# A change to a kernel

A Trainium2 kernel in Tile. Each change is traced through the code before it is run; then its result is given, and at the end why.

## The inputs

From the reference program:

~~~python
D_MODEL = 1024
BATCH = 1
SEQ = 256
DEPTH = 1
MEM_LEN = 256
EPS = 1e-6
LRU_WIDTH = 512
LRU_BLOCKS = 8
LRU_BLOCK = LRU_WIDTH // LRU_BLOCKS
CONV_WIDTH = 4
LRU_C = 8.0
MLA_HEADS = 8
QK_NOPE = 64
QK_ROPE = 32
QK_HEAD = QK_NOPE + QK_ROPE
V_DIM = 64
Q_LORA = 256
KV_LORA = 128
MLA_WIDTH = MLA_HEADS * V_DIM
ROPE_THETA = 10000.0
Q_BLOCK = 128
MIX_WIDTH = LRU_WIDTH + MLA_WIDTH
OFF_Y = LRU_WIDTH
OFF_CQ = 2 * LRU_WIDTH
OFF_CKV = OFF_CQ + Q_LORA
OFF_KR = OFF_CKV + KV_LORA
IN_COLS = OFF_KR + QK_ROPE
MEM_HEADS = 4
MEM_HEAD_DIM = 128
MEM_WIDTH = MEM_HEADS * MEM_HEAD_DIM
D_FF = 2816
FFN_CONV = 3
DEPTH_2 = 2
HEAD_DIM = 64
N_ATTN_HEADS = D_MODEL // HEAD_DIM
N_DIFF_HEADS = N_ATTN_HEADS // 4
DIL_GROUPS = ((128, 1), (512, 4), (2048, 16))
HEADS_PER_DIL = (N_ATTN_HEADS - N_DIFF_HEADS) // len(DIL_GROUPS)
N_DIL_HEADS = HEADS_PER_DIL * len(DIL_GROUPS)
DIL_WIDTH = N_DIL_HEADS * HEAD_DIM
DIFF_QK_DIM = HEAD_DIM // 2
DIFF_V_WIDTH = N_DIFF_HEADS * HEAD_DIM
def setup_inputs(seed=0):
    out = dict(first_inputs(seed))
    for name, value in second_inputs(seed + 1).items():
        if name != "x":
            out[name + "_2"] = value
    return out
def setup_inputs(seed=0):
    import zlib
    import numpy as np
    out = dict(_drawn_inputs(seed))
    spreads = {}
    factors = {'lru_b_a': 8.0,
     'lru_b_i': 8.0,
     'mem_attn_norm': 6.776,
     'mem_norm': 3.802,
     'mem_q_norm': 3.429,
     'mem_k_norm': 3.421,
     'ffn_conv_b': 3.707,
     'attn_norm_2': 2.848,
     'dil_q_gain_2': 8.0,
     'dil_k_gain_2': 8.0,
     'diff_q_gain_2': 8.0,
     'diff_k_gain_2': 5.434,
     'diff_lambda_q2_2': 6.539,
     'diff_lambda_k2_2': 2.824,
     'diff_out_gain_2': 24.886,
     'hgrn_norm_2': 33.785,
     'hgrn_out_gain_2': 109.476,
     'ffn_norm_2': 8.0,
     'moe_norm_2': 7.232}
    for name, (base, spread) in spreads.items():
        noise = np.random.default_rng([zlib.crc32(name.encode()), seed]).standard_normal(out[name].shape)
        drawn = base * np.exp(spread * noise) if base else spread * noise
        out[name] = __import__('jax').numpy.asarray(drawn.astype(out[name].dtype))
    for name, factor in factors.items():
        out[name] = (out[name] * factor).astype(out[name].dtype)
    return out
~~~

## The kernel

This version passes the check below. Parts that the changes do not touch are left out, as marked.

~~~python
from contextlib import ExitStack
import re
import numpy as np
import concourse.bass as bass
import concourse.tile as tile
from concourse import mybir
from concourse._compat import with_exitstack
F32 = mybir.dt.float32
F32R = mybir.dt.float32r
I32 = mybir.dt.int32
AF = mybir.ActivationFunctionType
ALU = mybir.AluOpType
AX = mybir.AxisListType
P = 128
T = 256
D = 1024
KD = D // P
# ... lines 18 to 38 left out
    at, out = 0, {}
    for name, w in widths:
        out[name] = (at, w)
        at += w
    return out, at
_PP = [
    ("attn_norm", 8), ("conv_w", 32), ("conv_b", 8), ("b_a", 8), ("b_i", 8), ("lam", 8),
    ("qa", 2), ("kva", 1), ("lru_on", 4), ("mem_attn_norm", 8), ("mem_norm", 8), ("memq", 1),
    ("ffn_norm", 8), ("fcw", 132), ("fcb", 44), ("attn_norm_2", 8), ("dilq", 1), ("dilk", 1),
    ("diffq", 1), ("diffk", 1), ("diffo", 1), ("ffn_norm_2", 8), ("hgrn_norm", 8), ("lb", 16),
    ("hgo", 1), ("mlaq", 32), ("mlak", 32), ("mlaqn", 1), ("mlakn", 1), ("mlao", 4), ("memk", 1), ("lams", 128),
    ("wr", 64), ("moe_g", 8),
]
_PPO, _PPN = _offsets(_PP)
_PP1 = _PPO["lru_on"][0]
_CC = [
    ("ident", 128), ("blk64", 128), ("blk32", 128), ("blkc64", 2), ("blkc32", 4), ("inv", 16),
    ("tri", 128), ("hmask", 128), ("reset", 256), ("iota1", 128), ("tri8", 64),
# ... lines 57 to 65 stand in the diff
s7 t6 ho1 t7 m2 ho9 o6 o7 | ho5 ho12 ho13 m3 ho14 ho2 sv ho6 sg ho10 ho3 a0 ho7 ho11 sv n0 a1 n1 x0 a2 ho15 n2 a3
pm x1 lg0 h0 x2 x3 h1 lg1 lg2 n3 lg3 h2 h3 tabm l0 rk l1 pl l2 ps sg oh l3 ga0 ga1 ga2 ga3"""
ORDER2 = """q0 q0 q0 k0 q3 n k0 q0 q3 lam sp q3 k0 k3 k3 k0 q3 k1 k3 k3 s3 s0 k1 k1 s1 q1 f0 k1 q1 s2 f1 q1 k2 s12 f2 k2 s13 q1
f3 k2 q2 f12 s14 q2 s15 f13 v0 s4 q2 s5 k2 f14 v0 s6 v1 q2 f4 v1 s7 s10 f6 s9 s8 v2 s11 f5 v2 f15 v3 v3 f11 vo0 f9
sh f8 f7 vo1 w13 f10 w15 w9 w12 w10 w14 w8 w11 w1 w0 w2 w6 w7 d0 w4 w5 d1 md0 w3 md1 g0 g1 g3 mq0 mr0 mr1 g2 mq1 O3
O1 O0 O2"""
OTHER = """af1 af2 af3 af4 af7 cv01 cv30 kT10 ka0 ka1 km1 kr0 kr1 me0 me1 me2 me3 mf0 qT00 qT04 qT10 qb1 va0 vm1"""
@with_exitstack
def tile_net(ctx, tc, A, out):
    nc = tc.nc
    V, S, G, PE = nc.vector, nc.scalar, nc.gpsimd, nc.tensor
    cpool = ctx.enter_context(tc.tile_pool(name="cst", bufs=1))
    rpool = ctx.enter_context(tc.tile_pool(name="res", bufs=1))
    wpool = ctx.enter_context(tc.tile_pool(name="wts", bufs=1))
    psum = ctx.enter_context(tc.tile_pool(name="psum", bufs=4, space=bass.MemoryType.PSUM))
    uid = [0]
    def nm(s):
        uid[0] += 1
        return f"{s}_{uid[0]}"
    def bank(tag="mm"):
        return psum.tile([P, 512], F32, tag=tag, name=nm(tag))
    xT = rpool.tile([P, KD, T], F32, tag="xT", name="xT")
    xin = A["xT"].rearrange("p (k t) -> p k t", k=KD)
# ... lines 89 to 91 left out
    def pv(name):
        o, w = _PPO[name]
        return pp[:, o:o + w]
# ... lines 95 to 97 left out
    ident = cv("ident")
# ... lines 99 to 129 left out
    def split(raw, hi, lo, eng=V):
        S.copy(hi, raw)
        eng.tensor_tensor(lo, raw, hi.bitcast(F32), op=ALU.subtract)
# ... lines 133 to 140 left out
        pool, tags, bufs = spot
        return [pool.tile([P, width], dtype, tag=t, bufs=bufs, name=nm(t)) for t in tags]
    def fetch(ap):
        raw, = place("raw", UC, F32)
# ... lines 145 to 148 left out
        raw = fetch(ap) if raw is None else raw
# ... lines 150 to 156 left out
    def mm3(o, w, wsl, x, xsl, start, stop):
        wh, wl = w
        xh, xl = x
        PE.matmul(o, lhsT=wh[wsl], rhs=xh[xsl], start=start, stop=False, skip_group_check=True)
        PE.matmul(o, lhsT=wl[wsl], rhs=xh[xsl], start=False, stop=False, skip_group_check=True)
        PE.matmul(o, lhsT=wh[wsl], rhs=xl[xsl], start=False, stop=stop, skip_group_check=True)
    def rsq(o, i, scale=1.0, post=None):
        act(o, i, AF.Ln, bias=eps, scale=scale)
        act(o, o, AF.Exp, scale=-0.5)
    def rsqrt(o, i, tmp, scale=1.0, t2=None):
# ... lines 167 to 171 left out
        V.tensor_scalar(x, i, scale, EPS, op0=ALU.mult, op1=ALU.add)
        V.tensor_scalar(o.bitcast(I32), x.bitcast(I32), 1, None, op0=ALU.logical_shift_right)
# ... lines 174 to 178 left out
    def spread(pool, r, tag="dg"):
        dg = pool.tile([P, 4, P] if tag == "pT" else [P, 2, P], F32, tag=tag, bufs=1 if tag == "dg" else 2, name=nm("dg"))
        o = bank()
        for t in range(2):
            V.tensor_scalar(dg[:, t, :], ident, r[:, t:t + 1], None, op0=ALU.mult)
# ... lines 184 to 192 left out
    def scaled(o, i, g, key, eng):
        if pick(key, eng) is S:
            S.activation(o, i, AF.Identity, scale=g)
        else:
            V.tensor_scalar(o, i, g, None, op0=ALU.mult)
    def flip(dst, srcs, rows, eng):
        b = bank()
        for j, s in enumerate(srcs):
            PE.transpose(b[:rows, j * P:(j + 1) * P], s, ident)
# ... lines 202 to 207 left out
    def squares(pool, src, tag="a8"):
        sq = pool.tile([P, KD, T], F32, tag=tag, name=nm("sq"))
        for k in range(0, KD, 2):
            S.activation(sq[:, k:k + 2, :], src[:, k:k + 2, :], AF.Square)
# ... lines 212 to 224 left out
    def gained(pool, src, gain, nb=KD, tag="a8"):
        hi = pool.tile([P, nb, T], F32R, tag=tag if tag == "a8" else "xgh", name=nm("xgh"))
        lo = pool.tile([P, nb, T], F32R, tag=tag if tag == "a8" else "xgl", name=nm("xgl"))
        for k in range(nb):
            S.activation(hi[:, k, :], src[:, k, :], AF.Identity, scale=gain[:, k:k + 1])
# ... lines 230 to 232 left out
    def proj(w, x, o):
        for k in range(KD):
            c = k * P
            mm3(o, w, (slice(None), slice(c, c + P)), x, (slice(None), k, slice(None)),
                k == 0, k == KD - 1)
# ... lines 238 to 241 left out
    def proj2_part(w, x, o, j, part, late=4):
        for k in (range(KD - late), range(KD - late, KD))[part]:
            mm3(o[:, j * T:(j + 1) * T], w[j], (slice(None), slice(k * P, (k + 1) * P)), x,
                (slice(None), k, slice(None)), k == 0 and j == 0, k == KD - 1)
# ... lines 246 to 250 left out
    def proj_k(w, x, k, acc, first, last):
        for f in range(8):
            c = f * P
            mm3(acc[f // 2][:, (f % 2) * T:(f % 2 + 1) * T], w, (slice(None), slice(c, c + P)),
                x, (slice(None), k, slice(None)), first and f % 2 == 0, last)
    def finish(w, xs, acc):
        for i in range(4):
            for j in range(2):
                x, k = xs[j]
                for f in (2 * i, 2 * i + 1):
                    c = f * P
                    mm3(acc[i][:, (f % 2) * T:(f % 2 + 1) * T], w[j], (slice(None), slice(c, c + P)),
# ... lines 263 to 268 left out
    px = ctx.enter_context(tc.tile_pool(name="px", bufs=1))
    S1 = ExitStack()
    pa = S1.enter_context(tc.tile_pool(name="pa", bufs=7))
# ... lines 272 to 277 left out
    xg = gained(px, xT, pv("attn_norm"), tag="xg")
    st = pa.tile([P, 96], F32, name="st", bufs=1)
    def pair(u, x, raw=None):
# ... lines 281 to 288 left out
    _, xr0 = pair(A["w_in"][1], xg, raw0)
# ... lines 290 to 294 left out
    _, xr1 = pair(A["w_in"][2], xg)
# ... lines 296 to 308 left out
    V.tensor_scalar(trn, trn, MAGIC, None, op0=ALU.add)
# ... lines 310 to 319 left out
    S.activation(z, pv("lam"), AF.Abs)
    act(z, z, AF.Exp, scale=-1.0)
    V.tensor_scalar(z2, z, 2.0, None, op0=ALU.add)
    V.reciprocal(z2, z2)
    V.tensor_tensor(z, z, z2, op=ALU.mult)
    V.tensor_tensor(z2, z, z, op=ALU.mult)
    V.tensor_scalar(sp, z2, 1.0 / 17, 1.0 / 15, op0=ALU.mult, op1=ALU.add)
    for d in (13, 11, 9, 7, 5, 3, 1):
        V.tensor_tensor(sp, sp, z2, op=ALU.mult)
        V.tensor_scalar(sp, sp, 1.0 / d, None, op0=ALU.add)
    V.scalar_tensor_tensor(sp, sp, 2.0, z, op0=ALU.mult, op1=ALU.mult)
    V.tensor_scalar(z, pv("lam"), -1.0, 0.0, op0=ALU.mult, op1=ALU.max)
    V.tensor_tensor(sp, sp, z, op=ALU.add)
    pos4, neg4 = lamp[:, 1, :], lamp[:, 2, :]
    V.tensor_scalar(pos4, sp, 4.0, None, op0=ALU.mult)
    V.tensor_scalar(neg4, sp, -4.0, None, op0=ALU.mult)
    hba, hbi = st[:, 64:72], st[:, 72:80]
    V.tensor_scalar(hba, pv("b_a"), 0.5, None, op0=ALU.mult)
    V.tensor_scalar(hbi, pv("b_i"), 0.5, None, op0=ALU.mult)
# ... lines 339 to 341 left out
    proj(w[0], xg, cqb[:, 0:T])
# ... lines 343 to 346 left out
    proj(w[1], xg, cqb[:, T:2 * T])
    sqc = pa.tile([P, 3, T], F32, tag="b3", bufs=5, name="sqc")
    S.activation(sqc[:, 0:2, :], cqp3, AF.Square)
    cq = pa.tile([P, 3, T], F32, tag="b3", bufs=5, name="cq")
    for b in range(2):
        S.activation(cq[:, b, :], cqp3[:, b, :], AF.Identity, scale=pv("qa")[:, b:b + 1])
# ... lines 353 to 359 left out
    def conv(b):
        for d in range(2):
            cw = lambda k: pv("conv_w")[:, (d * 4 + k) * 4 + b:(d * 4 + k) * 4 + b + 1]
            o, o0 = xc[:, b, d, :], 3 * d
            if pick(f"cv{b}{d}", S) is S:
                S.activation(o, xr[:, b, o0:o0 + T], AF.Identity, bias=pv("conv_b")[:, d * 4 + b:d * 4 + b + 1], scale=cw(0))
            else:
                V.tensor_scalar(o, xr[:, b, o0:o0 + T], cw(0), pv("conv_b")[:, d * 4 + b:d * 4 + b + 1],
# ... lines 368 to 370 left out
    def gate(b):
# ... lines 372 to 376 left out
        for d in range(2):
            c = d * 4 + b
            act(ga[:, b, d, :], gb[0][:, d * T:(d + 1) * T], AF.Tanh, bias=hba[:, c:c + 1], scale=0.5)
            act(gi[:, b, d, :], gb[1][:, d * T:(d + 1) * T], AF.Tanh, bias=hbi[:, c:c + 1], scale=0.5)
        for d in range(2):
            c = d * 4 + b
            act(la[:, b, d, :], ga[:, b, d, :], AF.Tanh, bias=pos4[:, c:c + 1], scale=pos4[:, c:c + 1])
# ... lines 384 to 387 left out
    def latent(t):
        tok = slice(t * P, (t + 1) * P)
        qn = pa.tile([P, 8, 96], F32, tag="b3", bufs=5, name=nm("qn"))
        kn = pa.tile([P, 8, 96], F32, tag="b3", bufs=5, name=nm("kn"))
        scr = pa.tile([P, 768], F32, tag="b3", bufs=5, name=nm("scr"))
# ... lines 393 to 395 left out
        for o, c0, n in ((qa, 0, 512), (qb, 512, 256)):
            for k in range(2):
                PE.matmul(o[:, :n], lhsT=cq[:, k, tok], rhs=uw["q"][:, k * 768 + c0:k * 768 + c0 + n],
# ... lines 399 to 403 left out
        for o, c0 in ((ka, 0), (va, 512)):
            PE.matmul(o, lhsT=cq[:, 2, tok], rhs=uw["kv"][:, c0:c0 + 512], start=True, stop=True)
        scaled(kn[:, :, 0:64], ka.rearrange("p (h d) -> p h d", h=8), scl[:, 2 + t:3 + t], f"ka{t}", S)
        scaled(vn[:, t, :], va, scl[:, 2 + t:3 + t], f"va{t}", S)
        S.activation(scr, qf, AF.Square)
        V.tensor_reduce(hs[:, t, 3, :], scr.rearrange("p (h d) -> p h d", h=8), axis=AX.X, op=ALU.add)
        k64 = scr[:, 0:512].rearrange("p (h d) -> p h d", h=8)
        S.activation(k64, kn[:, :, 0:64], AF.Square)
# ... lines 412 to 419 left out
        V.tensor_tensor(qn[:, :, 64:96], qn[:, :, 64:96], pv("mlaq")[:, None, :].to_broadcast([P, 8, 32]), op=ALU.mult)
# ... lines 421 to 428 left out
        V.tensor_tensor(kr[:, t, :], kr[:, t, :], pv("mlak"), op=ALU.mult)
        r1 = scr[:, 512:576].rearrange("p (a d) -> p a d", a=4)
        V.tensor_tensor(r1[:, 0], kr[:, t, 0:16], cs[:, t, 0, :], op=ALU.mult)
        V.tensor_tensor(r1[:, 1], kr[:, t, 16:32], cs[:, t, 1, :], op=ALU.mult)
        V.tensor_tensor(r1[:, 2], kr[:, t, 0:16], cs[:, t, 1, :], op=ALU.mult)
        V.tensor_tensor(r1[:, 3], kr[:, t, 16:32], cs[:, t, 0, :], op=ALU.mult)
        V.tensor_tensor(kr[:, t, 0:16], r1[:, 0], r1[:, 1], op=ALU.subtract)
        V.tensor_tensor(kr[:, t, 16:32], r1[:, 2], r1[:, 3], op=ALU.add)
# ... lines 437 to 441 left out
    V.tensor_tensor(gqk, pv("mlaqn"), pv("mlakn"), op=ALU.mult)
    qT = pa.tile([96, 8, T], F32, tag="a8", name="qT")
    kT = pa.tile([96, 8, T], F32, tag="a8", name="kT")
    def qk_flips(t):
        tok = slice(t * P, (t + 1) * P)
        for h in range(0, 8, 4):
            b = bank()
            for j in range(4):
                PE.transpose(b[:96, j * P:(j + 1) * P], kns[t][:, h + j, :], ident)
            scaled(kT[:, h:h + 4, tok], b[:96].rearrange("p (n t) -> p n t", n=4), gqk[:96], f"kT{t}{h}", S)
            flip(qT[:, h:h + 4, tok], [qns[t][:, h + j, :] for j in range(4)], 96, pick(f"qT{t}{h}", V))
    rx2 = st[:, 2:4]
    scl, scs_ = st[:, 4:8], st[:, 8:12]
    kr = pa.tile([P, 2, 32], F32, name="kr", bufs=1)
    uw = {}
    def gelu(i):
        y = pair(A["w_in"][3 + i], xg)[1]
# ... lines 459 to 477 stand in the diff
        small2 = bank("acc")
        for t in range(2):
            for k in range(2):
                PE.matmul(small2[:, t:t + 1], lhsT=sqc[:, k, t * P:(t + 1) * P], rhs=ones[:, 0:1],
                          start=k == 0, stop=k == 1)
        for t in range(2):
            PE.matmul(small2[:, 2 + t:3 + t], lhsT=sqc[:, 2, t * P:(t + 1) * P], rhs=ones[:, 0:1],
                      start=True, stop=True)
        V.tensor_tensor(rx2, rx, rx, op=ALU.mult)
        V.scalar_tensor_tensor(scs_[:, 0:2], small2[:, 0:2], 1.0 / 256, rx2, op0=ALU.mult, op1=ALU.mult)
        V.scalar_tensor_tensor(scs_[:, 2:4], small2[:, 2:4], 1.0 / 128, rx2, op0=ALU.mult, op1=ALU.mult)
        rsqrt(scl, scs_, st[:, 84:92])
        V.tensor_tensor(scl[:, 0:2], scl[:, 0:2], rx, op=ALU.mult)
        V.tensor_tensor(scl[:, 2:4], scl[:, 2:4], rx, op=ALU.mult)
    def low_weights():
# ... lines 493 to 496 left out
    def mem_part(what, u):
        if u == 0:
            mkv[what] = [bank("acc") for _ in range(2)]
        w = unit(A["w_mem_kv"][2 * what + u])
        for i in range(4):
            k = 4 * u + i
            for t in range(2):
                mm3(mkv[what][t], mp["mg"], (slice(None), k, slice(t * P, (t + 1) * P)), w[i // 2],
                    (slice(None), slice(i % 2 * 512, (i % 2 + 1) * 512)), k == 0, k == KD - 1)
    def mem_mean():
        small3 = bank()
        mean_tok(small3, mp["sqm"])
        rsqrt(rm, small3[:, 0:2], st[:, 40:44])
    vm = pa.tile([P, 2, 512], F32, tag="b4", bufs=4, name="vm")
    kTm = pa.tile([P, 4, T], F32, tag="b4", bufs=4, name="kTm")
    hm = pa.tile([P, 2, 2, 4], F32, name="hm", bufs=1)
    kms = []
    def mem_keys():
        for t in range(2):
            km = pa.tile([P, 512], F32, tag="om", bufs=2, name=nm("km"))
            ks = pa.tile([P, 768], F32, tag="b3", bufs=5, name=nm("ks"))
            kms.append(km)
            scaled(km, mkv[0][t], rm[:, t:t + 1], f"km{t}", S)
            S.activation(ks[:, 0:512], km, AF.Square)
            V.tensor_reduce(hm[:, 1, t, :], ks[:, 0:512].rearrange("p (h d) -> p h d", h=4), axis=AX.X, op=ALU.add)
            rsqrt(hm[:, 0, t, :], hm[:, 1, t, :], st[:, 44 + 8 * t:52 + 8 * t], 1.0 / 128)
            V.tensor_tensor(km.rearrange("p (h d) -> p h d", h=4), km.rearrange("p (h d) -> p h d", h=4),
                            hm[:, 0, t, :][:, :, None].to_broadcast([P, 4, P]), op=ALU.mult)
    def mem_flips():
        for t in range(2):
            b = bank()
            for h in range(4):
                PE.transpose(b[:, h * P:(h + 1) * P], kms[t][:, h * P:(h + 1) * P], ident)
            scaled(kTm[:, :, t * P:(t + 1) * P], b.rearrange("p (n t) -> p n t", n=4), pv("memk"), f"km{t}", S)
    memT = px.tile([P, KD, T], F32, tag="xgh", name="memT")
    nc.sync.dma_start(memT, A["memT"].rearrange("p (k t) -> p k t", k=KD))
    hsum = pa.tile([P, 4, T], F32, tag="b4", bufs=4, name="hsum")
    def recur(b):
        lb_ = pa.tile([P, 2, T], F32, tag="lb", bufs=1, name=nm("lb"))
        act(lb_, la[:, b], AF.Ln, bias=two1, scale=2.0)
        act(la[:, b], la[:, b], AF.Ln, bias=tiny, scale=4.0)
        for d in range(2):
            c = d * 4 + b
            act(ga[:, b, d, :], ga[:, b, d, :], AF.Exp, bias=neg4[:, c:c + 1], scale=neg4[:, c:c + 1])
        V.tensor_tensor(la[:, b], la[:, b], lb_, op=ALU.subtract)
        act(la[:, b], la[:, b], AF.Exp, bias=lhalf, scale=0.5)
# ... lines 543 to 548 left out
    mixh = pa.tile([P, KD, T], F32R, tag="a8", name="mixh")
    mixl = pa.tile([P, KD, T], F32R, tag="a8", name="mixl")
    pes, pTs, obs, oms = {}, {}, {}, {}
    def a_scores(i):
        t, h = i // 4, i % 4 * 2
        tok = slice(t * P, (t + 1) * P)
        s3 = bank().rearrange("p (h k) -> p h k", h=2)
        for j in range(2):
            PE.matmul(s3[:, j, :], lhsT=qT[:, h + j, tok], rhs=kT[:, h + j, :], start=True, stop=True)
        V.tensor_reduce(sm[:, t, 0, h:h + 2], s3, axis=AX.X, op=ALU.max)
# ... lines 559 to 561 left out
        for j in range(2):
            act(pe[:, j, :], s3[:, j, :], AF.Exp, bias=sm[:, t, 1, h + j:h + j + 1],
                scale=hs[:, t, 0, h + j:h + j + 1], accum_out=sm[:, t, 2, h + j:h + j + 1])
# ... lines 565 to 578 left out
    def a_norm(t):
        om = pa.tile([P, 512], F32, tag="om", bufs=2, name=nm("om"))
        scr = pa.tile([P, 768], F32, tag="b3", bufs=5, name=nm("scr"))
        oms[t] = om
        V.reciprocal(sm[:, t, 2, :], sm[:, t, 2, :])
        V.tensor_tensor(om.rearrange("p (h d) -> p h d", h=8), obs[t].rearrange("p (h d) -> p h d", h=8),
                        sm[:, t, 2, :][:, :, None].to_broadcast([P, 8, 64]), op=ALU.mult)
        S.activation(scr[:, 0:512], om, AF.Square, accum_out=st[:, 14 + t:15 + t])
        rsqrt(st[:, 12 + t:13 + t], st[:, 14 + t:15 + t], st[:, 80 + 2 * t:82 + 2 * t], 1.0 / 512)
        scaled(om, om, st[:, 12 + t:13 + t], f"om{t}", V)
    def a_out(t):
        tok = slice(t * P, (t + 1) * P)
        b = bank()
        for j in range(4):
            PE.transpose(b[:, j * P:(j + 1) * P], oms[t][:, j * P:(j + 1) * P], ident)
        for j in range(4):
            g1 = pv("mlao")[:, j:j + 1]
            src = b[:, j * P:(j + 1) * P]
            S.activation(mixh[:, 4 + j, tok], src, AF.Identity, scale=g1)
            V.scalar_tensor_tensor(mixl[:, 4 + j, tok], src, g1, mixh[:, 4 + j, tok].bitcast(F32),
                                   op0=ALU.mult, op1=ALU.subtract)
    def l_out():
        sq = pa.tile([P, 4, T], F32, tag="a8", name="sql")
        S.activation(sq, hsum, AF.Square)
# ... lines 603 to 605 left out
        for k in range(4):
            g1 = pv("lru_on")[:, k:k + 1]
            V.tensor_tensor(hsum[:, k, :], hsum[:, k, :], rl, op=ALU.mult)
            S.activation(mixh[:, k, :], hsum[:, k, :], AF.Identity, scale=g1)
            V.scalar_tensor_tensor(mixl[:, k, :], hsum[:, k, :], g1, mixh[:, k, :].bitcast(F32), op0=ALU.mult,
                                   op1=ALU.subtract)
    def mem_in():
        mp["mg"] = gained(pa, memT, pv("mem_norm"))
# ... lines 614 to 632 left out
    def m_in():
        dq["xg"] = gained(px, xT, pv("mem_attn_norm"), tag="xg")
        dq["sqq"] = pa.tile([P, 4, T], F32, tag="a8", name="sqq")
    def m_proj(hp):
        b = bank()
        qb[hp] = b.rearrange("p (b t) -> p b t", b=2)
        proj2(unit(A["w_mem_q"][hp]), dq["xg"], b)
# ... lines 640 to 645 left out
        V.tensor_tensor(ry2, ry, ry, op=ALU.mult)
    def m_query(hp):
        h2 = slice(2 * hp, 2 * hp + 2)
        scaled(qTm[:, h2, :], qb[hp], pv("memq"), f"qm{hp}", S)
        S.activation(dq["sqq"][:, h2, :], qb[hp], AF.Square)
# ... lines 651 to 663 left out
    def m_scores(h):
        s3 = bank().rearrange("p (t k) -> p t k", t=2)
        for t in range(2):
            PE.matmul(s3[:, t, :], lhsT=qTm[:, h, t * P:(t + 1) * P], rhs=kTm[:, h, :], start=True, stop=True)
        V.tensor_reduce(ss[:, 1, h, :], s3, axis=AX.X, op=ALU.max)
        return s3
    def m_exp(h, s3):
# ... lines 671 to 673 left out
        for t in range(2):
            act(pe[:, t, :], s3[:, t, :], AF.Exp, bias=ss[:, 2, h, t:t + 1],
                scale=ss[:, 0, h, t:t + 1], accum_out=ss[:, 3, h, t:t + 1])
# ... lines 677 to 686 left out
    def m_weigh(hp):
# ... lines 688 to 692 left out
                          rhs=mpT[h][:, k].rearrange("p t q -> p (t q)"), start=k == 0, stop=k == 1)
        oh = pa.tile([P, 2, T], F32R, tag="om", bufs=2, name=nm("oh"))
        ol = pa.tile([P, 2, T], F32R, tag="pe", bufs=3, name=nm("ol"))
        split(b.rearrange("p (b t) -> p b t", b=2), oh, ol)
        return oh, ol
    def m_out(hp, o, acc):
        w = unit(A["w_mem_o"][hp])
        if not acc:
            acc.extend(bank("acc") for _ in range(4))
        if hp:
            finish(w, [(o, 0), (o, 1)], acc)
            return
        for j in range(2):
            proj_k(w[j], o, j, acc, j == 0, False)
    macc = []
# ... lines 708 to 714 stand in the diff
                 K=lambda u: mem_part(0, u), V=lambda u: mem_part(1, u), memk=mem_keys, memf=mem_flips, aout=a_out,
                 lout=l_out, W=w_out, min=m_in, msq=m_sq, mmean=m_mean, Q=m_proj, mq=m_query, msc=lambda h: sc.__setitem__(h, m_scores(h)),
                 msl=m_scale, me=lambda h: m_exp(h, sc[h]), mv=m_values, mf=m_flip,
                 mw=lambda hp: mo.__setitem__(hp, m_weigh(hp)), mo=lambda hp: m_out(hp, mo[hp], macc))
    for step in ORDER.split():
        m = re.match(r"([a-zA-Z]+)(\d*)$", step)
        steps[m[1]](*([int(m[2])] if m[2] else []))
    add_out(macc)
    S1.close()
    def ffn(pool, wgu, wdn, gain, cell):
        xg = gained(px, xT, gain, tag="xg")
        sq = squares(pool, xT)
        acc = [bank("acc") for _ in range(4)]
        hs, prods = {}, {}
        stf = pool.tile([P, 8], F32, name="stf", bufs=1)
# ... lines 730 to 738 left out
        for i in range(NB_FF + LAG + 1):
            if i < NB_FF:
                w = unit(wgu[i])
                prods[i] = b = bank()
                if i == 0:
                    proj2(w, xg, b)
                else:
                    proj(w[0], xg, b[:, 0:T])
# ... lines 747 to 751 left out
                if i:
                    proj(w[1], xg, b[:, T:2 * T])
# ... lines 754 to 762 left out
    with tc.tile_pool(name="pf", bufs=1) as pf, tc.manual_schedule(engines={PE.engine}):
        def conv_cell(gu, b3, r, i):
            gs = pf.tile([P, 2, T], F32, tag="gs", bufs=2, name=nm("gs"))
            V.tensor_tensor(gs, b3, r[:, None, :].to_broadcast([P, 2, T]), op=ALU.mult)
            for j in range(2):
                f = j * NB_FF + i
                cw = lambda k: pv("fcw")[:, k * 44 + f:k * 44 + f + 1]
                src = gs[:, j, :]
                S.activation(gu[:, j, :], src, AF.Identity, bias=pv("fcb")[:, f:f + 1], scale=cw(1))
                V.scalar_tensor_tensor(gu[:, j, 1:T], src[:, 0:T - 1], cw(0), gu[:, j, 1:T], op0=ALU.mult, op1=ALU.add)
                V.scalar_tensor_tensor(gu[:, j, 0:T - 1], src[:, 1:T], cw(2), gu[:, j, 0:T - 1], op0=ALU.mult, op1=ALU.add)
        ffn(pf, A["w_ffn"], A["w_ffd"], pv("ffn_norm"), conv_cell)
    S2 = ExitStack()
    pb = S2.enter_context(tc.tile_pool(name="pb", bufs=4))
# ... lines 777 to 779 left out
    xg = gained(px, xT, pv("attn_norm_2"), tag="xg")
# ... lines 781 to 784 left out
    for i in range(2):
        V.scalar_tensor_tensor(la4[:, i, :], pv("lams")[:, i * 64:i * 64 + 32], 1.0,
                               pv("lams")[:, i * 64 + 32:i * 64 + 64], op0=ALU.mult, op1=ALU.mult,
# ... lines 788 to 795 left out
    def k_unit(i, rows=None):
# ... lines 797 to 799 left out
        gain, blk = (pv("dilk"), cv("blk64")) if i < 3 else (pv("diffk"), cv("blk32"))
        sk = pb.tile([P, 2, T], F32, tag="sk", bufs=2, name=nm("sk"))
        yield lambda: proj(w[0], xg, b[:, 0:T])
        yield lambda: proj(w[1], xg, b[:, T:2 * T])
        def evac():
            V.tensor_tensor(dst, b.rearrange("p (b t) -> p b t", b=2), rx2b(), op=ALU.mult)
            S.activation(sk, dst, AF.Square)
# ... lines 807 to 813 left out
    def q_unit(i):
        w = unit(A["w_qk"][i if i < 3 else 6])
        b = bank()
        b3 = b.rearrange("p (b t) -> p b t", b=2)
        gain, n, blk, d = (pv("dilq"), 2, cv("blkc64"), 64) if i < 3 else (pv("diffq"), 4, cv("blkc32"), 32)
        sk = pb.tile([P, 2, T], F32, tag="sk", bufs=2, name=nm("sk"))
        for part in range(2):
            if i == 0:
                yield lambda: [proj2_part(w, xg, b, j, part) for j in range(2)]
            else:
                yield lambda: proj(w[part], xg, b[:, part * T:(part + 1) * T])
        def evac():
            S.activation(sk, b3, AF.Square)
            S.activation(qT2[:, 2 * i:2 * i + 2, :], b3, AF.Identity, scale=gain)
# ... lines 828 to 843 left out
    def v_unit(u):
# ... lines 845 to 847 left out
        def tile_k(j):
            k = 2 * u + j
            for t in range(2):
                for c in range(2):
                    mm3(vb[2 * t + c], xg, (slice(None), k, slice(t * P, (t + 1) * P)), w[j],
                        (slice(None), slice(c * 512, (c + 1) * 512)), k == 0, k == KD - 1)
# ... lines 854 to 868 left out
    def head_scores(h):
        if h < 12:
            r0 = (h % 2) * 64
            probs[h] = scores(qT2[:, h // 2, :], kT2[:, h // 2, :], slice(r0, r0 + 64), h, h)
# ... lines 873 to 875 left out
        for i in range(2):
            r0 = (h % 2) * 64 + i * 32
            ss_.append(scores(qT2[:, 6 + h // 2, :], kT2[:, 6 + h // 2, :], slice(r0, r0 + 32),
# ... lines 879 to 882 left out
        for t, (a, e) in enumerate(SPAN):
            S.activation(ss_[0][:, a:e], ss_[0][:, a:e], AF.Identity, scale=ls[:, 2, t, c:c + 1])
# ... lines 885 to 896 left out
        V.tensor_tensor(rx2, r, r, op=ALU.mult)
# ... lines 898 to 901 left out
        V.tensor_scalar(nlam, nlam, LAM_INIT, None, op0=ALU.subtract)
    v2 = pb.tile([P, 2, D], F32, tag="a8", name="v2")
    def v_out(t):
        S.activation(v2[:, t, 0:512], vb[2 * t], AF.Identity, scale=rx[:, t:t + 1])
# ... lines 906 to 924 left out
        V.tensor_tensor(wgt, wgt, lse, op=ALU.mult)
# ... lines 926 to 937 left out
    def diff_norm(t):
# ... lines 939 to 943 left out
        S.activation(sd, o2[:, 768:D], AF.Square)
# ... lines 945 to 954 left out
    def mix(c, f0, n, gain=None):
        if not mixed:
            mixed.extend(pb.tile([P, KD, T], F32R, tag="a8", name=nm("mix")) for _ in range(2))
        tok = slice(c * P, (c + 1) * P)
        b = bank()
        for j in range(n):
            PE.transpose(b[:, j * P:(j + 1) * P], o2s[c][:, (f0 + j) * P:(f0 + j + 1) * P], ident)
        b3 = b.rearrange("p (n t) -> p n t", n=4)[:, 0:n]
        h, l = (m[:, f0:f0 + n, tok] for m in mixed)
        if gain is None:
            split(b3, h, l)
        else:
            S.activation(h, b3, AF.Identity, scale=gain)
            V.scalar_tensor_tensor(l, b3, gain, h.bitcast(F32), op0=ALU.mult, op1=ALU.subtract)
# ... lines 969 to 984 left out
    steps = dict(n=l_norm, lam=l_lam, sp=lambda: spr.__setitem__("x", spread(pb, rx)),
# ... lines 986 to 988 left out
                 md=lambda t: mix(t, 6, 2, pv("diffo")), O=a_out)
    for step in ORDER2.split():
        m = re.match(r"([a-zA-Z]+)(\d*)$", step)
        steps[m[1]](*([int(m[2])] if m[2] else []))
    add_out(a_acc)
    S2.close()
    with tc.tile_pool(name="pf2", bufs=1) as pf, tc.manual_schedule(engines={PE.engine}):
        def plain_cell(gu, b3, r, i):
            V.tensor_tensor(gu, b3, r[:, None, :].to_broadcast([P, 2, T]), op=ALU.mult)
        ffn(pf, A["w_ffn2"], A["w_ffd2"], pv("ffn_norm_2"), plain_cell)
# ... lines 999 to 1004 left out
    pc = SP.enter_context(tc.tile_pool(name="pc", bufs=1))
    S3.enter_context(tc.manual_schedule(engines={PE.engine}))
    xg = gained(px, xT, pv("hgrn_norm"), tag="xg")
# ... lines 1008 to 1017 left out
    def tmp(tag, bufs=2):
# ... lines 1019 to 1024 left out
    def q_unit(u, b3):
        q2 = qs[u]
        V.tensor_tensor(q2, b3, rx2b(), op=ALU.mult)
# ... lines 1028 to 1031 left out
    V.tensor_tensor(pv("wr").rearrange("p (k e) -> p k e", k=KD), pv("wr").rearrange("p (k e) -> p k e", k=KD),
                    pv("moe_g")[:, :, None].to_broadcast([P, KD, NE]), op=ALU.mult)
    lb0, lb1 = pv("lb")[:, 0:8], pv("lb")[:, 8:16]
# ... lines 1035 to 1038 left out
        V.tensor_tensor(mx, lb0, lb1, op=ALU.max)
        V.tensor_tensor(l0, lb0, mx, op=ALU.subtract)
        V.tensor_tensor(l1, lb1, mx, op=ALU.subtract)
        act(lsum, l0, AF.Exp)
        act(e1_, l1, AF.Exp)
        V.tensor_tensor(lsum, lsum, e1_, op=ALU.add)
        act(lsum, lsum, AF.Ln)
        V.tensor_tensor(l0, l0, lsum, op=ALU.subtract)
        V.tensor_tensor(l1, l1, lsum, op=ALU.subtract)
        V.tensor_tensor(cdif, l0, l1, op=ALU.subtract)
    dec = pc.tile([P, KD, 4], F32, name="dec", bufs=1)
    def f_unit(u, b3):
        fl, ta, tb = tmp("fl"), tmp("ta"), tmp("tb")
        lsn[u], bc[u] = two("lsn"), two("bc")
        V.tensor_tensor(fl, b3, rx2b(), op=ALU.mult)
        S.activation(ta, fl, AF.Abs)
        act(ta, ta, AF.Exp, scale=-1.0)
        act(ta, ta, AF.Ln, bias=one1)
        V.scalar_tensor_tensor(ta, fl, 0.0, ta, op0=ALU.min, op1=ALU.subtract)
# ... lines 1058 to 1062 left out
        act(tb, tb, AF.Exp, scale=-1.0)
        act(tb, tb, AF.Ln, bias=one1)
        V.tensor_tensor(ta, ta, tb, op=ALU.add)
# ... lines 1066 to 1068 left out
    def g_unit(u, b3):
        s2 = sg[u]
        ta = tmp("ta")
        V.scalar_tensor_tensor(s2, b3, -1.0, rx2b(), op0=ALU.mult, op1=ALU.mult)
        S.activation(ta, s2, AF.Abs)
        act(ta, ta, AF.Exp, scale=-1.0)
        act(ta, ta, AF.Ln, bias=one1)
        V.scalar_tensor_tensor(s2, s2, 0.0, ta, op0=ALU.max, op1=ALU.add)
# ... lines 1077 to 1098 left out
        V.tensor_tensor(qa, qa, q_, op=ALU.mult)
# ... lines 1100 to 1106 left out
    def h_scores(h):
        dm, qi, qa, ka, hb = hd[h]
        scb = bank()
        for c in range(4):
            r0, s0 = (c % 2) * 64, c * 64
            PE.matmul(scb[r0:r0 + 32, s0:s0 + 64], lhsT=ka[:, s0:s0 + 32], rhs=qa[:, s0:s0 + 64],
                      start=True, stop=True)
            PE.matmul(scb[r0 + 32:r0 + 64, s0 + 32:s0 + 64], lhsT=ka[:, s0 + 32:s0 + 64], rhs=hb[:, c, :],
                      start=True, stop=True)
        for p in range(2):
            PE.transpose(scb[:, 256 + p * P:256 + (p + 1) * P], dm[:, p * P:(p + 1) * P], ident)
# ... lines 1118 to 1152 left out
    def h_square(hp, obk):
        so = sqo[hp] = tmp("fl")
        S.activation(so, obk.rearrange("p (b t) -> p b t", b=2), AF.Square)
    def h_norm(hp, obk, n=2):
# ... lines 1157 to 1159 left out
        PE.matmul(mb_, lhsT=ones, rhs=sqo[hp].rearrange("p b t -> p (b t)"), start=True, stop=True)
# ... lines 1161 to 1163 left out
        for j in ways:
            act(ro[:, j], m3[:, j], AF.Ln, bias=eps, scale=1.0 / 128)
            V.scalar_tensor_tensor(ro[:, j], ro[:, j], 0.5, sg[hp][:, j], op0=ALU.mult, op1=ALU.add)
        for j in ways:
            o = og[:, 2 * hp + j.start:2 * hp + j.stop, :]
            act(ro[:, j], ro[:, j], AF.Exp, scale=-1.0)
            V.scalar_tensor_tensor(o, o3[:, j], pv("hgo"), ro[:, j], op0=ALU.mult, op1=ALU.mult)
# ... lines 1171 to 1173 left out
    def v_unit(u):
# ... lines 1175 to 1177 left out
        for j in range(2):
            k = 2 * u + j
            for t in range(2):
                for c in range(2):
                    mm3(vb[2 * t + c], xg, (slice(None), k, slice(t * P, (t + 1) * P)), w[j],
                        (slice(None), slice(c * 512, (c + 1) * 512)), k == 0, k == KD - 1)
            yield
    def v_out(t):
        S.activation(vi[:, t, 0:512], vb[2 * t], AF.Identity, scale=rx[:, t:t + 1])
        V.tensor_scalar(vi[:, t, 512:D], vb[2 * t + 1], rx[:, t:t + 1], None, op0=ALU.mult)
    def x_flip(n):
        t, half = n // 2, n % 2
        b = bank()
        for j in range(4):
            PE.transpose(b[:, j * P:(j + 1) * P], xT[:, half * 4 + j, t * P:(t + 1) * P], ident)
        S.copy(xtok[:, t, half * 512:(half + 1) * 512], b)
    hacc = {}
    def ho(t, c, u, w):
        if u == 0:
            hacc[t, c] = bank("acc")
        for j in range(2):
            mm3(hacc[t, c], (oh[u], ol[u]), (slice(None), j, slice(t * P, (t + 1) * P)), w[j],
# ... lines 1200 to 1214 left out
    def project(n):
        b3s[n] = pair(A["w_hqf"][n] if n < 8 else A["w_hg"][n - 8], xg)
# ... lines 1217 to 1221 left out
    steps = dict(p=project, n=lambda: norms(st3, sq), sp=lambda: spr.__setitem__("x", spread(pc, rx, "kt")),
# ... lines 1223 to 1225 left out
    for step in ORDER3.split("|")[0].split():
        m = re.match(r"([a-zA-Z]+)(\d*)$", step)
        steps[m[1]](*([int(m[2])] if m[2] else []))
# ... lines 1229 to 1249 left out
    steps = []
    for i in range(NE * NG + 1):
        if i < NE * NG:
            steps.append(("G", *seq[i], i))
        if i:
            steps.append(("D", *seq[i - 1], i - 1))
    uses = [(q, j, n) for what, q, j, i in steps for n in ((0, 1) if what == "G" else (2,))]
# ... lines 1257 to 1268 left out
    raws, parts, spent, held = [], [], set(), {}
# ... lines 1270 to 1297 left out
    xt = px.tile([P, KD, T], F32, tag="xgl", bufs=1, name="xt")
# ... lines 1299 to 1308 left out
    def quarter_norm(n):
        t, c = quarters[n]
        S.activation(bank(), xtok[:, t, c * 512:(c + 1) * 512], AF.Square, accum_out=qsum[:, n:n + 1])
# ... lines 1312 to 1332 left out
    moe_g = pv("moe_g")
    def token_high(n):
        t, c = quarters[n]
        cols = slice(c * 512, (c + 1) * 512)
        S.activation(uh[:, t, cols], xtok[:, t, cols], AF.Identity, scale=ru[:, t:t + 1])
# ... lines 1338 to 1342 left out
    wr = pv("wr").rearrange("p (k e) -> p k e", k=KD)
    banks = {}
    def logits(n):
# ... lines 1346 to 1348 left out
        for k in range(4 * c, 4 * c + 4):
            PE.matmul(banks["l"][:, t * 8:t * 8 + 8], lhsT=xt[:, k, t * P:(t + 1) * P], rhs=wr[:, k, :],
                      start=k == 0, stop=k == KD - 1)
    L = rank = s1 = s2 = sel = gate = pos1 = tmp2 = pl = posr = gater = None
    def ranks():
        nonlocal L, rank, s1, s2, sel, gate, pos1, tmp2, pl, posr, gater
        L, rank, s1, s2, sel, gate, pos1, tmp2, pl, posr, gater = (rt[:, i] for i in range(11))
# ... lines 1356 to 1358 left out
        V.tensor_tensor(cmp, other, own, op=ALU.is_gt)
        V.tensor_tensor(ceq, other, own, op=ALU.is_ge)
        V.copy_predicated(cmp, cv("tri8").bitcast(I32).rearrange("p (a b) -> p a b", a=8)[:, None].to_broadcast([P, 2, 8, 8]),
                          ceq)
        V.tensor_reduce(rank, cmp, axis=AX.X, op=ALU.add)
        V.tensor_scalar(sel, rank, 2.0, None, op0=ALU.is_lt)
# ... lines 1365 to 1379 left out
        V.tensor_tensor(c1, other, own, op=ALU.is_gt)
        V.tensor_tensor(c2, other, own, op=ALU.is_ge)
# ... lines 1382 to 1388 left out
        V.tensor_reduce(o, c1, axis=AX.X, op=ALU.add)
# ... lines 1390 to 1400 left out
    def order_gates():
        for t in range(2):
            V.tensor_copy(gater[:, t, 0:1], gate[:, t, 0:1])
            by_rank(gater[:, t, 1:8], gate[:, t, 1:8])
# ... lines 1405 to 1410 left out
        V.tensor_reduce(cnt, left, axis=AX.X, op=ALU.max)
# ... lines 1412 to 1421 left out
    v1, v2_, w1, w2 = (st4[:, 8 + 2 * i:10 + 2 * i] for i in range(4))
    def gates():
        V.tensor_scalar(s1, rank, 0.0, None, op0=ALU.is_equal)
        V.tensor_scalar(s2, rank, 1.0, None, op0=ALU.is_equal)
        V.tensor_tensor(tmp2, s1, L, op=ALU.mult)
        V.tensor_reduce(v1, tmp2, axis=AX.X, op=ALU.add)
        V.tensor_tensor(tmp2, s2, L, op=ALU.mult)
        V.tensor_reduce(v2_, tmp2, axis=AX.X, op=ALU.add)
        V.tensor_tensor(v2_, v2_, v1, op=ALU.subtract)
        V.tensor_tensor(v2_, v2_, ru, op=ALU.mult)
# ... lines 1432 to 1434 left out
        V.tensor_scalar(w1, v2_, 1.0, None, op0=ALU.add)
        V.reciprocal(w1, w1)
        V.tensor_tensor(w2, w1, v2_, op=ALU.mult)
        V.tensor_tensor(gate, s1, w1[:, :, None].to_broadcast([P, 2, 8]), op=ALU.mult)
        V.tensor_tensor(tmp2, s2, w2[:, :, None].to_broadcast([P, 2, 8]), op=ALU.mult)
        V.tensor_tensor(gate, gate, tmp2, op=ALU.add)
    def one_back(key, ranks_):
        b = bank()
        n = len(ranks_)
        for j in range(n):
            for t in range(2):
                c = (2 * j + t) * P
                PE.transpose(b[:, c:c + P], oneh[key][:, t, j, :].bitcast(F32), ident)
# ... lines 1448 to 1459 left out
    def gather(p, fp, js=(0, 1)):
        js = [j for j in js if j < len(TOGETHER[p])]
        qs_ = [TOGETHER[p][j] for j in js]
        if fp == 0:
            for q in qs_:
                if not wide(q):
                    if not narrow_x:
                        narrow_x.append(px.tile([P, 2, KD, P], F32, tag="xgl", bufs=1, name="xs"))
                elif q % 2:
                    gx[q] = [ptk.tile([P, 1024], F32R, tag=t, bufs=1, name=nm("xg" + t)).rearrange("p (k s) -> p k s", k=KD)
                             for t in ("hi", "lo")]
                else:
                    x = px.tile([P, 2, KD, P], F32R, tag="xgh", bufs=1, name=nm("xgh"))
# ... lines 1473 to 1486 left out
        for f in o:
            g = moe_g[:, f:f + 1]
            for i, q in enumerate(qs_):
                w = o[f][:, i * P:(i + 1) * P]
                if wide(q):
                    xh, xl = gx[q]
                    S.activation(xh[:, f, :], w, AF.Identity, scale=g)
                    V.scalar_tensor_tensor(xl[:, f, :], w, g, xh[:, f, :].bitcast(F32), op0=ALU.mult, op1=ALU.subtract)
                else:
                    S.activation(narrow_x[0][:, q % 2, f, :], w, AF.Identity, scale=g)
    tail = dict(o=heads_out, ho=ho_part, m=lambda hp: h_norm(hp, obs[hp], 1), sv=split_next, sg=lambda: split_next(G),
# ... lines 1498 to 1512 left out
    def flip_h(i):
        b = bank()
        h = hb.pop(i)
        if wide(seq[i][0]):
            for n in range(2):
                PE.transpose(b[:, n * P:(n + 1) * P], h[:, n * P:(n + 1) * P], ident)
# ... lines 1519 to 1521 left out
        else:
            PE.transpose(b[:, 0:P], h, ident)
# ... lines 1524 to 1526 left out
    def scatter(q):
# ... lines 1528 to 1530 left out
        for c in range(2):
            S.activation(yh[:, c, :], yb[q][c], AF.Identity, scale=g)
# ... lines 1533 to 1537 left out
        PE.matmul(b, lhsT=back[q][:, t * P:(t + 1) * P], rhs=yh[:, c, :], start=True, stop=False)
        PE.matmul(b, lhsT=back[q][:, t * P:(t + 1) * P], rhs=yl[:, c, :], start=False, stop=True)
# ... lines 1540 to 1565 left out
    def step_wide(what, q, j, i):
        if what == "G":
            b = bank()
            for n in range(4):
                w = piece()
                for c in range(2):
                    mm3(b, gx[q], (slice(None), 2 * n + c, slice(None)), w,
# ... lines 1573 to 1584 left out
        else:
            hT = hTs.pop(i)
            for n in range(2):
                w = piece()
                for c in range(2):
                    mm3(yb[q][c], hT, (slice(None), n, slice(None)), w, (slice(None), slice(c * 512, (c + 1) * 512)),
# ... lines 1591 to 1619 left out
    for what, q, j, i in steps:
# ... lines 1621 to 1641 left out
    def expert_rest(r, e):
        xg = px.tile([P, KD, P], F32, tag="xgh", bufs=1, name=nm("rx"))
        for fp in range(2):
# ... lines 1645 to 1653 left out
            for j in range(4):
                f = 4 * fp + j
                V.tensor_scalar(xg[:, f, :], b[:, j * P:(j + 1) * P], moe_g[:, f:f + 1], None, op0=ALU.mult)
        yb = [bank("acc") for _ in range(2)]
        for j in range(NG):
            b = bank()
            for half in range(2):
                w = fetch(A["w_moe"][e, j, half])
                for k in range(4):
                    PE.matmul(b, lhsT=xg[:, half * 4 + k, :], rhs=w[:, k * 512:(k + 1) * 512],
# ... lines 1664 to 1668 left out
            for i in range(2):
                PE.transpose(b[:, i * P:(i + 1) * P], h[:, i * P:(i + 1) * P], ident)
# ... lines 1671 to 1678 left out
        for c in range(2):
            S.activation(y[:, c, :], yb[c], AF.Identity, scale=gsl[:, r:r + 1])
# ... lines 1681 to 1718 left out
def _ffn(gate, up, down):
    return np.concatenate([_lay_a(gate, 1), _lay_a(up, 1)], axis=2), _lay_k(down, 2)
def _consts():
# ... lines 1722 to 1724 left out
    parts["ident"] = np.eye(P)
# ... lines 1726 to 1756 left out
def lay(x):
# ... lines 1758 to 1760 left out
    o["xT"] = np.ascontiguousarray(x["x"][0].T.reshape(KD, P, T).transpose(1, 0, 2)).reshape(P, KD * T)
    o["memT"] = np.ascontiguousarray(x["mem"][0].T.reshape(KD, P, T).transpose(1, 0, 2)).reshape(P, KD * T)
    o["pos"] = np.ascontiguousarray(x["positions"].reshape(2, P).T)
    p = {
        "attn_norm": _colsT(x["attn_norm"]), "conv_w": _colsT(x["lru_conv_w"]),
        "conv_b": _colsT(x["lru_conv_b"]), "b_a": _colsT(x["lru_b_a"]), "b_i": _colsT(x["lru_b_i"]),
        "lam": _colsT(x["lru_lambda"]), "qa": _colsT(x["q_a_norm"]), "kva": _colsT(x["kv_a_norm"]),
# ... lines 1768 to 1777 left out
        "memk": _colsT(x["mem_k_norm"]), "moe_g": _colsT(x["moe_norm_2"]),
        "lams": np.concatenate([_bc(x["diff_lambda_q1_2"]), _bc(x["diff_lambda_k1_2"]),
                                _bc(x["diff_lambda_q2_2"]), _bc(x["diff_lambda_k2_2"])], axis=1),
        "wr": x["moe_w_router_2"][0].reshape(KD, P, NE).transpose(1, 0, 2).reshape(P, KD * NE),
# ... lines 1782 to 1836 left out
~~~

## The check

Each version is built for the chip and then run in the instruction-level simulator with its race detector on. The run must end, and the outputs must be finite and agree with the reference within bounds. A version can fail by a data race, a semaphore race, a deadlock, NaN or inf, wrong values, a read of memory that it has not written, or a refusal by the build. The simulator fills memory that was never written with NaN and refuses most reads of bytes that still belong to an earlier tile. Tile gives a tile its slot at its first write; tiles of one tag take their slots in the order in which the code first writes them, while other ready work may be reordered; a deadlock over slots is found when the kernel is built. The race detector takes semaphore waits and drains, with what follows from them, as order. Queue order serves between TensorE's matmuls and transposes, except in the row-tile case below; on another engine it does not order a compute instruction's write after an earlier compute instruction's read, whatever the distance. It also counts as data races, when nothing orders them, two engines on one PSUM bank and 32-partition quadrant, reads included; two matmuls from different row tiles of one tiling mode into one bank and quadrant; and two Pool instructions in which different Q7 cores both read or both write the same 16 partitions, the cores being counted from each operand's start partition. A wait on an engine's compute instruction covers its earlier compute instructions. Most reads of SBUF or PSUM bytes last written under another tensor's name are refused, padding included.

## Change 1, to the kernel above

~~~diff
--- before.py
+++ after.py
@@ -57,9 +57,9 @@
     ("iota64", 128),
 ]
 _CCO, _CCN = _offsets(_CC)
-ORDER = """tabg gelu0 conv1 loww conv0 gate1 lowk gate0 lows gelu1 latent0 conv3 conv2 gate2 gate3 latent1 memin tabe flips0
-K0 flips1 s0 K1 f0 r2 s1 r3 s2 s3 r1 memmean r0 w0 f1 f2 s4 s5 w1 f3 s6 w2 s7 f4 f5 w3 w4 f6 lout w5 f7 w6 n0 w7 n1
-aout0 aout1 W0 memk W1 W3 W2 min Q0 msq memf mmean mq0 Q1 msc0 msl0 msc1 me0 mq1 msl1 msc3 me1 V0 me3 msc2 mf0 me2
+ORDER = """tabg gelu0 conv1 loww conv0 gate1 lowk gate0 lowf lows gelu1 latent0 conv3 conv2 gate2 gate3 latent1 memin tabe flips0
+K0 flips1 s0 K1 f0 r2 s1 r3 s2 s3 r1 memmean r0 w0 f1 f2 s4 s5 w1 f3 s6 w2 s7 f4 f5 w3 memk w4 f6 lout w5 f7 w6 n0 w7 n1
+W0 aout0 aout1 W1 W3 W2 min Q0 msq memf mmean mq0 Q1 msc0 msl0 msc1 me0 mq1 msl1 msc3 me1 V0 me3 msc2 mf0 me2
 V1 mf1 mf2 mv mw0 mf3 mw1 mo0 mo1"""
 ORDER3 = """xf0 p1 n p0 sp q0 p2 p3 q1 q2 q3 p5 tab p4 f0 f1 d0 v0 d1 v0 v1 xf1 xf2 v1 v2 v2 v3 s0 v3 s1 vo0 vo1 d2 t0 p8 t1 p6
 g0 o0 xf3 f2 s2 d3 p7 t2 f3 o1 d4 s3 m0 p9 t3 o2 d5 s4 p10 o3 t4 g1 g2 d6 p11 s5 o4 d7 m1 ho4 s6 t5 g3 ho0 ho8 o5
@@ -459,19 +459,24 @@
         g = gy[:, 2 * i:2 * i + 2, :]
         V.tensor_tensor(g, y, rx2b, op=ALU.mult)
         act(g, g, AF.Gelu_apprx_tanh)
+    low = {}
     def low_k():
         w = unit(A["w_in_c"])
         ckp = bank()
         proj(w[0], xg, ckp[:, :T])
+        krf = bank()
+        for k in range(KD):
+            mm3(krf[:32, :T], w[1], (slice(None), slice(k * 32, (k + 1) * 32)), xg, (slice(None), k, slice(None)),
+                k == 0, k == KD - 1)
+        krs = pa.tile([P, 2, T], F32, tag="pe", bufs=3, name="krs")[:32, 0, :]
+        V.tensor_copy(krs, krf[:32, :T])
+        S.activation(sqc[:, 2, :], ckp[:, :T], AF.Square)
+        S.activation(cq[:, 2, :], ckp[:, :T], AF.Identity, scale=pv("kva"))
+        low["krs"] = krs
+    def low_flip():
         krp = bank()
         for t in range(2):
-            for k in range(KD):
-                o = krp[:, t * 32:(t + 1) * 32]
-                wsl = (slice(None), slice(k * 32, (k + 1) * 32))
-                xsl = (slice(None), k, slice(t * P, (t + 1) * P))
-                mm3(o, xg, xsl, w[1], wsl, k == 0, k == KD - 1)
-        S.activation(sqc[:, 2, :], ckp[:, :T], AF.Square)
-        S.activation(cq[:, 2, :], ckp[:, :T], AF.Identity, scale=pv("kva"))
+            PE.transpose(krp[:, t * 32:(t + 1) * 32], low["krs"][:, t * P:(t + 1) * P], ident[:32, :32])
         for t in range(2):
             scaled(kr[:, t, :], krp[:, t * 32:(t + 1) * 32], rx[:, t:t + 1], f"kr{t}", V)
     def low_scale():
@@ -708,7 +713,7 @@
     def m_values():
         for t in range(2):
             scaled(vm[:, t, :], mkv[1][t], rm[:, t:t + 1], f"vm{t}", S)
-    steps = dict(conv=conv, gate=gate, gelu=gelu, lowk=low_k, lows=low_scale, loww=low_weights, latent=latent,
+    steps = dict(conv=conv, gate=gate, gelu=gelu, lowk=low_k, lowf=low_flip, lows=low_scale, loww=low_weights, latent=latent,
                  flips=qk_flips, tabg=lambda: table("gelu_apprx_tanh_and_others"),
                  tabe=lambda: table("natural_log_exp_and_others"),
                  s=a_scores, f=a_flip, w=a_weigh, n=a_norm, r=recur, memin=mem_in, memmean=mem_mean,
~~~

### Trace

1. The diff, hunk by hunk.
- ORDER: `lowf` is inserted after `gate0`. `memk` moves from after `W0` to between `w3` and `w4`. `W0` moves ahead of `aout0 aout1`. These touch tags "om" (bufs=2), "b3", "acc", "mm" and the `mixh`/`mixl` blocks.
- `low_k`: a new bank `krf`, 8 × 3 matmuls into `krf[:32, :256]`, a new SBUF tile `krs` (tag "pe", bufs=3), and one Vector copy. The squares and `cq[:, 2, :]` writes stay.
- `low_flip`: bank `krp`, two transposes of [32, 128] into [128, 32], then the unchanged `scaled` into `kr`.
- `steps`: adds `lowf=low_flip`.

2. `krf` shapes. For k=0 the stationary operand is `w[1][:, 0:32]`, the moving one `xg[:, 0, :]` of 256 columns; k=3 takes columns 96:128; k=7 takes 224:256. The output is 32 partitions × 256 fp32 = 1 KiB, inside one bank. `start` is set on k==0's first matmul only and `stop` on k==7's last. The removed code used the same 32-column slices of `w[1]` as the moving operand, so this computes the transposed product with the same contraction. Three products hi·hi, lo·hi, hi·lo are kept. Nothing is lost here.

3. Does anyone read unwritten bytes of `krs`? The handle is `[:32, 0, :]`, 32 × 256. `V.tensor_copy(krs, krf[:32, :T])` writes all of it. Reads are `low["krs"][:, 0:128]` and `[:, 128:256]` on those 32 partitions. VectorE may read PSUM and write SBUF. `low_k` runs at `lowk`, before `lowf`, so the dictionary entry exists. Covered.

4. The transposes: `in` is [32, 128], identity `ident[:32, :32]`, output [128, 32] at columns 0:32 and 32:64 of `krp`. Both start at partition 0, hence the same row tile, so queue order serves. A transpose leaves tokens on the partitions, which is the layout `scaled(kr[:, t, :], krp[...], rx[:, t:t+1])` expects. All 128 × 64 values are written before they are read. This agrees with the old contents of `krp`.

5. Tag "pe", three slots: does `krs` hold one too long? Its last readers are the `lowf` transposes, ahead of `s0`, whose `pe` tile is one of the next printed users. The slot is free before the score steps need it. `sqc[:, 2, :]` is written at `lowk` and read at `lows`; `kr` is written at `lowf`, before `latent0`. These orders hold.

6. `W0` before `aout0`. `l_out` writes `mixh[:, k, :]` for k 0 to 3 and runs at `lout`, after `f6`; `a_out` writes blocks 4 to 7. `w_out` is left out, so which blocks `W0` reads is not printed, and no fault can be fixed on it. The accumulators of `mkv[0]` are released by `memk`'s reads, now earlier than before.

7. `memk` earlier: are its inputs ready? `mkv[0]` is written by `K0` and `K1`, and `rm` by `memmean`, all earlier in ORDER than `w3`. The values are ready. `ks` takes a "b3" slot briefly.

8. What does `memk` keep? `km = pa.tile([P, 512], F32, tag="om", bufs=2, ...)` runs for t=0 and t=1. The first write to each is `scaled(km, mkv[0][t], ...)`. So km0 and km1 fill both "om" slots. Their last readers are in `mem_flips`: `PE.transpose(b[:, h * P:(h + 1) * P], kms[t][:, h * P:(h + 1) * P], ident)`. `memf` still stands after `W2 min Q0 msq`.

9. Who asks for "om" between `memk` and `memf`? `a_norm`: `om = pa.tile([P, 512], F32, tag="om", bufs=2, ...)`, at `n0` and `n1`, which now come after `memk` (w3 memk w4 f6 lout w5 f7 w6 n0 w7 n1). Slots by hand: km0 → slot 0, km1 → slot 1, om of n0 → needs a release of km0, om of n1 → needs a release of km1. In the old ORDER the sequence was om0, om1, released by `aout0 aout1`, then km0, km1, released by `memf`; two slots were enough.

10. Can another order free km0 first? Could the scheduler run `memf`'s transposes before `aout0`? `mem_flips` opens with `b = bank()`, tag "mm". `a_out` also opens with `b = bank()`, tag "mm", earlier in the code. Tiles of one tag get their first writes in code order, so `memf`'s bank cannot be first written until `aout0`'s bank has been. The first write into `aout0`'s bank is `PE.transpose(..., oms[t][...], ident)`, which reads om0.

11. The alternative first write order, om0 before km0, is ruled out by the same rule: "om" tiles are first written in code order, and `memk` precedes `n0`. Both uses are in pool `pa` with bufs=2, so there is no third slot.

12. The cycle then reads: om0's first write (`V.tensor_tensor(om..., obs[t]..., ...)`) waits for km0's release. That release waits for `memf`'s transposes. `memf`'s bank comes after `aout0`'s bank in tag "mm". `aout0`'s transposes wait for om0. Each link is on a printed line, and no timing enters it.

13. Weighing. The `low_k`/`low_flip` rewrite closes in shape, layout and slots. The `W0` move rests on unprinted lines. The `memk` move makes a slot cycle through "om" and "mm" that exists on every schedule, and slot cycles are found when the kernel is built, before any value or race can be seen. The forecast is a deadlock.

Verdict before the run: it deadlocks (chance of passing: 4 in 100).

### Result

The version deadlocked.

~~~text
DeadlockException: Deadlock detected!
Tile om_138_1237 (needed by I-1240, InstTensorTensor from kernel.py::589) is waiting for a slot of tag 'om' of pool 'pa' (bufs=2); all of that tag's slots are held by km_128_1152, km_130_1170.
Tile hi_159_1425 (needed by I-1427, InstTensorCopy from kernel.py::131) is waiting for a slot of tag 'hi' of pool 'wts' (bufs=4); all of that tag's slots are held by hi_147_1283, hi_149_1287, hi_154_1367, hi_156_1371.
Tile acc_144_1279 (needed by I-1303, InstMatmult from kernel.py::160) is waiting for a slot of tag 'acc' of pool 'psum' (bufs=4); all of that tag's slots are held by acc_109_1068, acc_132_1188, acc_142_1277, acc_143_1278.
Tile raw_193_1785 (needed by I-1786, InstDMACopy from kernel.py::145) is waiting for a slot of tag 'raw' of pool 'wts' (bufs=4); all of that tag's slots are held by raw_158_1423, raw_163_1481, raw_171_1563, raw_181_1661.
If the tiles on a line above must be live at the same time, raise bufs= for their tag or give some of them another tag.
  line 1838, in kernel: with _tile.TileContext(nc) as tc:
~~~

## Trying a fix

Steps 8 to 12 found it: om_138_1237, the tile of a_norm, lacks one of the 2 "om" slots because km_128_1152 and km_130_1170 hold both until memf. The stalled "acc", "hi" and "raw" lines follow from it. A repair must keep the keys outside "om"; moving memk behind aout would leave W0's accumulators waiting.

~~~diff
--- before.py
+++ after.py
@@ -519,5 +519,5 @@
     def mem_keys():
         for t in range(2):
-            km = pa.tile([P, 512], F32, tag="om", bufs=2, name=nm("km"))
+            km = pa.tile([P, 512], F32, tag="b3", bufs=5, name=nm("km"))
             ks = pa.tile([P, 768], F32, tag="b3", bufs=5, name=nm("ks"))
             kms.append(km)
~~~

With the keys in "b3", om0 and om1 have both "om" slots, so n0 and n1 can release the context banks while memk has released the key banks for W0. Two key tiles of 512 floats fit the existing 768-float slots, so no space is added. Three of the 5 slots remain for ks and scr. The risk is a long-lived "b3" tile on a left-out line, or a fault in the new order that the deadlock hid. Chance of passing: 80 in 100.

The patched version passed the check.

The pass confirms that the build finds an order for every tile once the keys leave "om", and that the outputs agree; it was not run on a chip. The patch cures the fault and takes back no part of the change. It gives up two of the five "b3" slots until `memf`. That moving `memk` behind the `aout` steps would leave the accumulators of `W0` waiting was a guess at left-out lines, and no run tested it. The keys also did not have to leave "om": enough further slots for that tag, as the message advises, would break the same wait, though that was not run either.

## Why change 1 failed

A tile keeps its slot until its last reader, and tiles of one tag are first written in code order. Both `km` tiles are read last in `mem_flips`, so they hold both slots against the "om" tiles of `n0` and `n1`, which the code first writes between `memk` and `memf`. `mem_flips` cannot run early to free them: its first "mm" bank comes after that of `aout0`, whose first write is a transpose that reads the "om" tile of `n0`. In the earlier ORDER `memk` followed `aout0 aout1`, so the transposes that free both `om` tiles stood ahead of the first `km`, and two slots were enough.

On a chip. The build stops while the instructions are being ordered, so no program exists and nothing reaches a chip.

The trace in hindsight. The deciding steps are 8 to 12. Step 6 left the `W0` move open because `w_out` is not printed; the message's "acc" line shows a matmul, likely its own, waiting too. The patched version keeps that move, so it was no second fault. The passing run also covers the `krf`, `krs` and transpose rewrite of steps 2 to 5 in the simulator, though no run tested it alone. Step 5 leans on a left-out `pe` allocation.

To carry over. When a step moves earlier in a hand-written order, list each tile it keeps until a later step, and see that the tag has slots left for its tiles first written between the two. Those tiles may take turns in a slot as their own readers finish, but none can start while the kept tiles hold every slot.
